# A change to a kernel

A Trainium2 kernel in raw Bass. Each change is traced through the code before it is run; then its result is given, and at the end why.

## The inputs

From the reference program:

~~~python
D_MODEL = 2048
BATCH = 1
SEQ = 256
DEPTH = 1
DEC_BATCH = 8
DEC_SEQ = 1
PAST_LEN = 2048
PAGE_SIZE = 128
POOL_WIDTH = D_MODEL // 2
POOL_WINDOWS = (2, 4, 8, 16)
N_POOL_GROUPS = len(POOL_WINDOWS)
POOL_GROUP = POOL_WIDTH // N_POOL_GROUPS
POOL_HIST = max(POOL_WINDOWS) - 1
CONV_WIDTH = D_MODEL // 2
CONV_K = 3
CONV_HIST = CONV_K - 1
D_FF = 4 * D_MODEL
IN_WIDTH = POOL_WIDTH + 3 * CONV_WIDTH + 2 * D_MODEL
N_ADA = 6
ALPHA = (2 * DEPTH) ** 0.25
BETA = (8 * DEPTH) ** -0.25
LN_EPS = 1e-5
kernel_name = "gated_pool_shortconv_deepnorm_adaln_step"
_drawn_inputs = setup_inputs
def setup_inputs(seed: int = 0) -> dict:
    key = jax.random.key(seed)
    ks = jax.random.split(key, 32)
    f32 = jnp.float32
    def nrm(k, shape, s):
        return jax.random.normal(k, shape, f32) * s
    d = {}
    d["x_prompt"] = nrm(ks[0], (BATCH, SEQ, D_MODEL), 1.0)
    d["x_sample"] = nrm(ks[1], (DEC_BATCH, DEC_SEQ, D_MODEL), 1.0)
    d["state_pool"] = nrm(ks[2], (DEPTH, DEC_BATCH, POOL_HIST, POOL_WIDTH), 1.0)
    d["state_conv"] = nrm(ks[3], (DEPTH, DEC_BATCH, CONV_HIST, CONV_WIDTH), 1.0)
    d["c_prompt"] = nrm(ks[4], (BATCH, D_MODEL), 1.0)
    d["c_sample"] = nrm(ks[5], (DEC_BATCH, D_MODEL), 1.0)
    d["w_ada"] = nrm(ks[6], (DEPTH, D_MODEL, N_ADA * D_MODEL), 0.3 * D_MODEL ** -0.5)
    d["b_ada"] = nrm(ks[7], (DEPTH, N_ADA * D_MODEL), 0.02)
    d["w_in"] = nrm(ks[8], (DEPTH, D_MODEL, IN_WIDTH), D_MODEL ** -0.5)
    d["pool_grp_w"] = nrm(ks[9], (DEPTH, N_POOL_GROUPS, POOL_GROUP, POOL_GROUP), POOL_GROUP ** -0.5)
    d["pool_scale"] = 1.0 + nrm(ks[10], (DEPTH, POOL_WIDTH), 0.1)
    d["conv_w"] = nrm(ks[11], (DEPTH, CONV_K, CONV_WIDTH), CONV_K ** -0.5)
    d["w_pool_up"] = nrm(ks[12], (DEPTH, POOL_WIDTH, D_MODEL), POOL_WIDTH ** -0.5)
    d["w_conv_up"] = nrm(ks[13], (DEPTH, CONV_WIDTH, D_MODEL), CONV_WIDTH ** -0.5)
    d["w_o"] = nrm(ks[14], (DEPTH, D_MODEL, D_MODEL), BETA * D_MODEL ** -0.5)
    d["ln1_g"] = 1.0 + nrm(ks[15], (DEPTH, D_MODEL), 0.05)
    d["ln1_b"] = nrm(ks[16], (DEPTH, D_MODEL), 0.02)
    d["w_ff1"] = nrm(ks[17], (DEPTH, D_MODEL, D_FF), D_MODEL ** -0.5)
    d["b_ff1"] = nrm(ks[18], (DEPTH, D_FF), 0.02)
    d["w_ff2"] = nrm(ks[19], (DEPTH, D_FF, D_MODEL), BETA * D_FF ** -0.5)
    d["b_ff2"] = nrm(ks[20], (DEPTH, D_MODEL), 0.02)
    d["ln2_g"] = 1.0 + nrm(ks[21], (DEPTH, D_MODEL), 0.05)
    d["ln2_b"] = nrm(ks[22], (DEPTH, D_MODEL), 0.02)
    return d
def setup_inputs(seed=0):
    import zlib
    import numpy as np
    out = dict(_drawn_inputs(seed))
    spreads = {}
    factors = {'pool_scale': 7.652, 'ln1_b': 2.88, 'b_ff1': 8.0, 'b_ff2': 8.0, 'ln2_b': 2.831}
    for name, (base, spread) in spreads.items():
        noise = np.random.default_rng([zlib.crc32(name.encode()), seed]).standard_normal(out[name].shape)
        drawn = base * np.exp(spread * noise) if base else spread * noise
        out[name] = __import__('jax').numpy.asarray(drawn.astype(out[name].dtype))
    for name, factor in factors.items():
        out[name] = (out[name] * factor).astype(out[name].dtype)
    return out
~~~

## The kernel

This version passes the check below. Parts that the changes do not touch are left out, as marked.

~~~python
from contextlib import ExitStack
import concourse.bass as bass
from concourse import mybir
F32 = mybir.dt.float32
F32R = mybir.dt.float32r
ALU = mybir.AluOpType
ACT = mybir.ActivationFunctionType
ds = bass.ds
P = 128
D = 2048
PROMPT = 256
NS = 8
TOK = PROMPT + NS
SEQS = 1 + NS
# ... lines 15 to 24 left out
UC = 512
MT = UC // P
US = KC * UC
RAW = 4
HL = 2
BANKS = 4
AR = 2
# ... lines 32 to 43 left out
T_WO = T_UP + 2 * NT
T_FF = T_WO + NT
# ... lines 46 to 55 left out
ROWS = 35
# ... lines 57 to 70 left out
C_ID, C_SEL = 0, 128
# ... lines 72 to 78 left out
def build_layer(nc, a, o):
    with ExitStack() as ctx:
        def sb(name, shape, dt=F32):
            return ctx.enter_context(nc.sbuf_tensor(name, shape, dt))
# ... lines 83 to 86 left out
        def sem(name):
            return ctx.enter_context(nc.semaphore(name))
        raw = sb("raw", [P, RAW, US])
# ... lines 90 to 93 left out
        ada_raw = sb("ada_raw", [P, AR, US])
# ... lines 95 to 105 left out
        G = sb("G", [P, 2 * NT, TOK])
# ... lines 107 to 112 left out
        ada_row = sb("ada_row", [P, UC])
# ... lines 114 to 118 left out
        rcol = sb("rcol", [P, 2])
        ident = cst[:, C_ID:C_ID + P]
# ... lines 121 to 127 left out
        def quad_slot(spare, k):
            t = slice(spare, spare + 8) if k else slice(0, 8)
            return Uf[:, t, :].rearrange("p t n -> p (t n)")[:, 0:US]
        slots = ada_raw[:, :, :].rearrange("p s (c n) -> p s c n", c=KC)
# ... lines 132 to 137 left out
        rstd, off = G[:, NT + 8, :], G[:, NT + 9, :]
# ... lines 139 to 142 left out
        row_f = ada_raw[0:ROWS, 0, :]
        row_r = overlay("row_r", [P, US], F32R, at_ada)[0:ROWS, :]
        row_hi = overlay("row_hi", [P, UC], F32R, at_row)[0:ROWS, :]
        table_one, table_d, stat_d, stat_l = (mask[:, i:i + 1] for i in range(4))
        g_part, b_part = slice(0, 3), slice(32, 35)
        stat_r = overlay("stat_r", [P, PROMPT], F32R, at_c)[0:ROWS, :]
        stat_hi, stat_t = Gr[:, NT + 4, 0:PROMPT], G[:, NT + 5, 0:PROMPT]
        y_rows = G[:, NT + 7, 0:NS * NT]
        std_rec = G[:, NT + 7, NS * NT:NS * NT + NS]
        pair, sum_x = Uf[:, 8:10, :], Uf[:, 10:12, :]
        early_sum, last_sum, off_sq, guess, var = (Uf[:, i, :] for i in (12, 13, 14, 15, 8))
        banks = ctx.enter_context(nc.psum_tensor("main", [P, BANKS, 512], F32))
        bank = [banks[:, i, :] for i in range(BANKS)]
        ps_ada = ctx.enter_context(nc.psum_tensor("ps_ada", [P, 512], F32))
        ps_adat = ctx.enter_context(nc.psum_tensor("ps_adat", [P, 512], F32))
        ps_a = ctx.enter_context(nc.psum_tensor("ps_a", [P, 512], F32))
        ps_b = ctx.enter_context(nc.psum_tensor("ps_b", [P, 512], F32))
# ... lines 160 to 176 left out
        psum_free = sem("psum_free")
# ... lines 178 to 197 left out
        avg_ready, ln_in, ln_mean, ln_d, ln_sq, ln_sums, ln_moment, ln_var, ln_std, ln_norm = (
            sem("avg_ready"), sem("ln_in"), sem("ln_mean"), sem("ln_d"), sem("ln_sq"), sem("ln_sums"),
            sem("ln_moment"), sem("ln_var"), sem("ln_std"), sem("ln_norm"))
        u2_coef, u2_hi_ready, u2_ready, res_ready, sum_zeroed = (
            sem("u2_coef"), sem("u2_hi_ready"), sem("u2_ready"), sem("res_ready"), sem("sum_zeroed"))
        r_ready, h_hi_ready, h_ready = sem("r_ready"), sem("h_hi_ready"), sem("h_ready")
        y_tiles, y_psum, y_by_act, y_by_dve = sem("y_tiles"), sem("y_psum"), sem("y_by_act"), sem("y_by_dve")
# ... lines 205 to 211 stand in the diff
        def vector_rows(name):
            src = a[name][0]
            return (src.rearrange("k (r n) -> (k r) n", n=P) if len(src.shape) == 2
                    else src.rearrange("(r n) -> r n", n=P))
        def rows(w):
# ... lines 217 to 225 left out
        gap_slot = [ada_raw[:, 0, :], ada_raw[:, 1, :], eight_flat(Uf, 0), eight_flat(Uf, 16),
                    eight_flat(PB, 8), eight_flat(PB, 16), eight_flat(PB, 24), eight_flat(PB, 0)]
        gap_slot += [gap_slot[k] for k in (0, 1, 4, 5)]
        gap_after = {8: 0, 9: 1, 10: 4, 11: 5}
        x_bank = [ps_a, ps_b]
        section_bank = [ps_a, ps_ada, ps_adat, ps_ada]
# ... lines 232 to 238 stand in the diff
            else:
                eng.wait_ge(y_by_act, by_act.index(k) + 1)
        def landed(n):
            return 16 * (n + 1)
        def slot_free(n):
# ... lines 244 to 254 left out
        def bank_free(t):
            return t + 1
        def pair_free(t):
            return t + BANKS - 1
        def half_cols(n):
            return slice(n % HU * HW, n % HU * HW + HW)
# ... lines 261 to 264 left out
        def _(sp):
            def load_main(s, n, src, size=US):
                sp.wait_ge(unit_split, slot_free(n))
                chunks = size // src.shape[-1]
                dst = raw[:, s, 0:size].rearrange("p (c n) -> p c n", c=chunks)
                sp.dma_start(dst, src).then_inc(raw_landed[s], 16)
            def load_ada(b, u, col):
                s = u % AR
                sp.wait_ge(ada_used, slot_free(ADA_UNITS * (b - 2) + u))
                sp.dma_start(ada_u[:, s], w_ada[u][:, :, ds(col, UC)]).then_inc(ada_landed[s], 16)
# ... lines 275 to 277 left out
            def load_quad(q, i, units):
                b, n0, spare = q * 4 + i, q * 16, 40 - q * 16
                for u in units:
                    if u < AR:
                        sp.wait_ge(ada_used, slot_free(ADA_UNITS * (b - 2) + u))
                        dst, landing = ada_raw[:, u, :], ada_landed[u]
# ... lines 284 to 288 left out
                    if i < 2:
                        col = ((SH1, SC1)[i] + q * 4 + 4) * P
                        sp.dma_start(by_chunk(dst), w_ada[u][:, :, col:col + UC]).then_inc(landing, 16)
# ... lines 292 to 297 left out
            def load_section_pair(b, j, k0, section):
                for u in range(j + 1 - AR, j + 1):
                    s = u % AR
                    sp.wait_ge(ada_used, slot_free(ADA_UNITS * (b - 2) + u))
                    sp.dma_start(ada_raw[:, s, :], section_rows(k0 + u, section)).then_inc(ada_landed[s], 16)
            def load_first(b, u):
                for h, tile in enumerate((SH1, SC1)):
# ... lines 305 to 307 left out
            def load_in(n):
                if n < 2 * HU:
                    load_main(n % RAW, n, w_half[n // HU][:, :, half_cols(n)])
                else:
                    load_main(n % RAW, n, w_in[0][:, :, n * UC:(n + 1) * UC])
            sp.dma_start(raw[0:SEQS - NS, 3, :], a["c_prompt"]).then_inc(c_landed, 16)
            sp.dma_start(raw[SEQS - NS:SEQS, 3, :], a["c_sample"]).then_inc(c_landed, 16)
            xp = a["x_prompt"][0].rearrange("(t p) n -> t p n", p=P)
            first = raw[:, 0, :].rearrange("p (c n) -> p c n", c=2)
# ... lines 317 to 320 left out
            sp.dma_start(first[:, :, 0:UC], w_half[0][:, :, 0:UC]).then_inc(half_landed, 16)
            for t in range(2):
                sp.dma_start(x_rows[:, t, X_FIRST * P:UC], xp[t][:, X_FIRST * P:UC]).then_inc(more_x_landed, 16)
            sp.dma_start(first[:, :, UC:HW], w_half[0][:, :, UC:HW]).then_inc(raw_landed[0], 16)
# ... lines 325 to 334 left out
            for t in range(2):
                sp.dma_start(x_rows[:, t, UC:D], xp[t][:, UC:D]).then_inc(rest_landed, 16)
# ... lines 337 to 347 left out
            def load_in_block(q, i):
                for j in range(4):
                    load_main(j, q * 16 + i * 4 + j, w_in[q][:, :, (i * 4 + j) * UC:(i * 4 + j + 1) * UC])
# ... lines 351 to 357 left out
            for i in range(4):
                for j in range(4):
                    load_main(j, i * 4 + 48 + j, w_in[3][:, :, (i * 4 + j) * UC:(i * 4 + j + 1) * UC])
# ... lines 361 to 364 left out
            def load_up(n, with_ada, first=False):
                if first:
                    load_section_pair(n + A_UP, 1, n * 4, SC2)
                for j in range(4):
                    load_main(j, n * 4 + U_UP + j, (w_pu if j < 2 else w_cu)[j % 2][:, :, ds(n * UC, UC)])
                    if with_ada and j % AR and not (first and j == 1):
                        load_section_pair(n + A_UP, j, n * 4, SC2)
            def load_wo(n):
                for j in range(4):
                    load_main(j, n * 4 + U_WO + j, w_o[j][:, :, ds(n * UC, UC)])
# ... lines 375 to 386 left out
            def load_ff1(q, i, j):
                load_main(j, q * 32 + i * 4 + U_FF + j, w_ff1[j][:, :, ds((q * 4 + i) * UC, UC)])
            def load_ff2(q):
                with sp.Fori(0, 4) as i:
                    for j in range(4):
                        load_main(j, q * 32 + i * 4 + U_FF + 16 + j,
                                  w_ff2[ds(q * 4 + j, 1)][0][:, :, ds(i * UC, UC)])
# ... lines 394 to 416 left out
                    load_ff1(0, i, j)
            load_ff2(0)
            with sp.Fori(1, 4) as q:
                with sp.Fori(0, 4) as i:
                    for j in range(4):
# ... lines 422 to 431 stand in the diff
        @block.gpsimd
        def _(pool):
            nc.gpsimd.memset(c_t[:, :, :], 0.0).then_inc(zeroed, 1)
            pool.wait_ge(first_landed[ADA_UNITS - 1], 16)
            for at, n, name in MORE_VECTORS:
# ... lines 437 to 442 left out
            g_tt, g_ts, g_cp = nc.gpsimd.tensor_tensor, nc.gpsimd.tensor_scalar, nc.gpsimd.tensor_copy
# ... lines 444 to 447 left out
            for k in range(CH):
                w = vec[:, V_CONV + PT * k:V_CONV + PT * (k + 1)].unsqueeze(2).to_broadcast([P, PT, NS])
                g_tt(hd[:, :, k], hd[:, :, k], w, ALU.mult)
            pool.drain()
            g_tt(hd[:, :, 0], hd[:, :, 0], hd[:, :, 1], ALU.add).then_inc(hist_ready, 1)
            pool.wait_ge(z_scaled, 1)
            def window(dst, src, first, step):
                g_tt(dst[:, first:PT, step:PROMPT], src[:, first:PT, step:PROMPT],
# ... lines 456 to 463 left out
            for g, s in enumerate(sums):
                two = slice(2 * g, 2 * g + 2)
                fix = cst[:, C_FIX + 16 * g:C_FIX + 16 * g + 16].unsqueeze(1).to_broadcast([P, 2, 16])
                g_tt(s[:, :, 0:16], s[:, :, 0:16], fix, ALU.mult)
                g_tt(s[:, :, PROMPT:TOK], B8[:, two, PROMPT:TOK], hist_sum[:, two, :], ALU.add)
            pool.drain()
            for g, s in enumerate(sums):
                two = slice(2 * g, 2 * g + 2)
                g_tt(A8[:, two, :], s, z8[:, two, :], ALU.subtract)
# ... lines 473 to 475 left out
            g_tt(U[:, POOL_LO:POOL_LO + PT, :], A8, U[:, POOL_HI:POOL_HI + PT, :].bitcast(F32),
# ... lines 477 to 496 left out
            g_tt(seq_tmp, sc2, per_seq(V_B1), ALU.mult)
            pool.drain()
            g_tt(sh2, sh2, seq_tmp, ALU.add)
            g_tt(sc2, sc2, per_seq(V_G1), ALU.mult)
            pool.drain().then_inc(u2_coef, 1)
            pool.wait_ge(section_ready, 4)
            g_ts(res_scale, vec[:, V_G1:V_G1 + NT], ALPHA, None, ALU.mult)
            g_ts(alpha_b, vec[:, V_B1:V_B1 + NT], ALPHA, None, ALU.mult)
            g_tt(res_bias, ga2, per_seq(V_BFF2), ALU.mult)
            pool.drain()
            g_tt(res_bias, res_bias, alpha_b.unsqueeze(2).to_broadcast([P, NT, SEQS]), ALU.add)
            pool.drain()
            for t in range(NT):
                g_ts(X[:, t, 0:PROMPT], G[:, t, 0:PROMPT], res_scale[:, t:t + 1], res_bias[:, t, 0:1],
                     ALU.mult, ALU.add)
            xs = X[:, :, PROMPT:TOK]
            g_tt(xs, G[:, 0:NT, PROMPT:TOK], res_scale.unsqueeze(2).to_broadcast([P, NT, NS]), ALU.mult)
            pool.drain()
            g_tt(xs, xs, res_bias[:, :, 1:SEQS], ALU.add)
            pool.drain().then_inc(res_ready, 1)
            pool.wait_ge(ada_used, section_used(3))
            nc.gpsimd.memset(ada_raw[:, 0, :], 0.0)
# ... lines 519 to 524 stand in the diff
            pool.wait_ge(part_done, done(U_FF + 3 * 32 + 15))
            nc.gpsimd.memset(sum_x, 0.0).then_inc(sum_zeroed, 1)
            pool.wait_ge(mask_ready, 1)
            pool.wait_ge(rows_landed, 6 * 16)
            for c in range(4):
                cols = slice(c * UC, (c + 1) * UC)
                g_cp(row_hi, row_f[:, cols])
                g_ts(row_f[:, cols], row_f[:, cols], table_one[0:ROWS], None, ALU.mult)
                pool.drain()
                g_ts(row_hi, row_hi.bitcast(F32), table_d[0:ROWS], None, ALU.mult)
                pool.drain()
                r = g_tt(row_r[:, cols], row_f[:, cols], row_hi.bitcast(F32), ALU.add)
                pool.drain()
            r.then_inc(rows_ready, 1)
            g_s = G[:, 0:NT, PROMPT:TOK]
            pool.wait_ge(ln_var, 2)
# ... lines 541 to 546 stand in the diff
            pool.drain()
            g_tt(y_rows.rearrange("p (s t) -> p t s", t=NT), g_s,
                 vec[:, V_B2:V_B2 + NT].unsqueeze(2).to_broadcast([P, NT, NS]), ALU.add).then_inc(ys_ready, 1)
        @block.scalar
        def _(act):
            def hi_part(s, nth, n, size=US):
                act.wait_ge(raw_landed[s], landed(nth))
                act.wait_ge(part_done, split_slot_free(n))
                nc.scalar.activation(w_hi[:, s % HL, 0:size], raw[:, s, 0:size], ACT.Copy).then_inc(hi_ready, 1)
# ... lines 556 to 562 left out
            def copy_row(g, b):
# ... lines 564 to 571 left out
                nc.scalar.copy(ada_row[:, :], ps_ada[:, :]).then_inc(row_copied, 1)
            def copy_samples(tiles, src):
                return nc.scalar.copy(X[:, tiles, PROMPT:TOK], src.rearrange("p (t s) -> p t s", s=NS))
            def copy_x(tiles):
                for t in tiles:
                    act.wait_ge(x_psum, t + 1)
                    src = bank[t][:, 0:PROMPT] if t < X_FIRST else x_bank[t % 2][:, 0:PROMPT]
                    if t in (X_FIRST, X_FIRST + 1):
                        src = ps_a[:, (t - X_FIRST) * PROMPT:(t - X_FIRST + 1) * PROMPT]
                    r = nc.scalar.copy(X[:, t, 0:PROMPT], src)
                    if t == 0:
                        r = copy_samples(slice(0, X_FIRST), bank[0][:, PROMPT:PROMPT + X_FIRST * NS])
                    if t == X_FIRST:
                        r = copy_samples(slice(X_FIRST, NT), ps_b[:, S_PS:S_PS + (NT - X_FIRST) * NS])
                    r.then_inc(x_ready, 1)
            def second_u():
# ... lines 588 to 593 left out
                nc.scalar.copy(U[:, 2:4, :], Uf[:, KC + 2:KC + 4, :]).then_inc(u_hi_ready, 1)
            def copy_scale_row():
                act.wait_ge(scale_rows, 1)
                act.wait_ge(vec_psum, 1)
                nc.scalar.copy(ada_row[:, 2 * P:UC], ps_scale[:, 2 * P:UC]).then_inc(scale_copied, 1)
# ... lines 599 to 603 left out
            def copy_shift_row():
                act.wait_ge(first_rows, 1)
                nc.scalar.copy(ada_row[:, 0:2 * P], ps_ada[:, 0:2 * P]).then_inc(row_copied, 1)
            def first_hi(p):
                hi, r = (w[:, 0, :].rearrange("p (c n) -> p c n", c=2)[:, :, p * 2 * P:(p + 1) * 2 * P]
                         for w in (w_hi, raw))
                nc.scalar.activation(hi, r, ACT.Copy).then_inc(half_hi, 1)
            def first_u(t):
                act.wait_ge(u_shifted, t + 1)
                nc.scalar.copy(U[:, t, :], Uf[:, KC + t, :]).then_inc(u_hi_ready, 1)
            def half_of(w, h):
                return w[:, 0, :].rearrange("p (c n) -> p c n", c=2)[:, :, h * UC:(h + 1) * UC]
# ... lines 616 to 626 left out
            nc.scalar.activation(half_of(w_hi, 1), half_of(raw, 1), ACT.Copy).then_inc(hi_ready, 1)
            for n in range(N_IN):
# ... lines 629 to 631 left out
                if n == 3:
                    act.wait_ge(hist_psum, 1)
                    nc.scalar.copy(vec[:, 0:P], ps_b[:, V_PS:V_PS + P])
                    nc.scalar.copy(vec[:, V_B2:V_ALL], ps_b[:, V_PS + P:V_PS + P + NT])
                    for g, w in enumerate(POOL_W):
                        nc.scalar.mul(hist_sum[:, 2 * g:2 * g + 2, :],
                                      ps_b[:, 2 * g * NS:2 * (g + 1) * NS].rearrange("p (t s) -> p t s", t=2), 1.0 / w)
                    nc.scalar.copy(hist_conv[:, :, :].rearrange("p t (k s) -> p t k s", k=CH),
# ... lines 640 to 689 left out
            def stage_state():
                act.wait_ge(state_psum, 1)
                nc.scalar.copy(zs[0:ALL_ROWS, 0:512], ps_a[0:ALL_ROWS, :]).then_inc(state_staged, 1)
                nc.scalar.copy(zs[0:ALL_ROWS, 512:1024], ps_b[0:ALL_ROWS, :]).then_inc(state_staged, 1)
# ... lines 694 to 713 left out
            def last_squares(l):
                act.wait_ge(u2_coef, 1)
                nc.scalar.activation(hist_sum[:, 0, 0:1], ones[:, 0:1], ACT.Sqrt)
# ... lines 717 to 730 left out
            def std(l):
                if l:
                    act.wait_ge(off_ready, 1)
                    act.wait_ge(mask_ready, 1)
                    nc.scalar.copy(stat_hi[g_part], off[g_part, 0:PROMPT])
                    nc.scalar.activation(stat_t[g_part], off[g_part, 0:PROMPT], ACT.Identity,
                                         scale=stat_l[g_part]).then_inc(off_parts, 1)
                act.drain()
                act.wait_ge(ln_var, l + 1)
                nc.scalar.activation(rstd, var, ACT.Sqrt).then_inc(ln_std, 1)
# ... lines 741 to 749 left out
            for t in range(KC):
# ... lines 751 to 755 left out
                nc.scalar.copy(U[:, t, :], Uf[:, KC + t, :]).then_inc(u2_hi_ready, 1)
            for k in range(2):
# ... lines 758 to 761 left out
                nc.scalar.copy(U[:, 8 + 2 * k:10 + 2 * k, :],
                               Uf[:, 12 + 2 * k:14 + 2 * k, :]).then_inc(u2_hi_ready, 1)
            for c in range(2, 4):
# ... lines 765 to 769 left out
                nc.scalar.copy(U[:, 8 * c:8 * c + 4, :], Uf[:, 8 * c + 4:8 * c + 8, :]).then_inc(u2_hi_ready, 1)
            def square(b, i):
# ... lines 772 to 775 left out
                nc.scalar.copy(H[:, 4 * i:4 * i + 4, :], r).then_inc(h_hi_ready, 1)
            def ff_quarter(q, first=False, last=False):
                for i in range(4):
                    for j in range(4):
                        if j == 3:
                            square(q * 4 + i + 1, i)
                        if first and i == 0 and j == 0:
                            continue
# ... lines 784 to 792 left out
                            for t in range(NT - MT):
                                scale_y(t)
            ff_quarter(0, first=True)
            with act.Fori(1, 3) as q:
                ff_quarter(q)
# ... lines 798 to 819 stand in the diff
        def _(dve):
            tt, ts, stt, cp = (nc.vector.tensor_tensor, nc.vector.tensor_scalar,
                               nc.vector.scalar_tensor_tensor, nc.vector.tensor_copy)
            def lo_part(s, n, size=US):
                dve.wait_ge(hi_ready, n + 1)
                tt(w_lo[:, s % HL, 0:size], raw[:, s, 0:size], w_hi[:, s % HL, 0:size].bitcast(F32),
                   ALU.subtract).then_inc(unit_split, 1)
            def take_ada(g, *tiles):
# ... lines 828 to 831 left out
                if len(tiles) == 2:
                    for k, tile in enumerate(tiles):
# ... lines 834 to 837 left out
                for k, tile in enumerate(tiles):
                    at = w - SEQS * (k + 1)
                    bias = vec[:, ds(tile + V_BADA, MT)].unsqueeze(2).to_broadcast([P, MT, SEQS])
                    part = ada[:, ds(tile, MT), :] if len(tiles) == 2 else src[:, :, at:at + SEQS]
                    r = tt(ada[:, ds(tile, MT), :], part, bias, ALU.add)
# ... lines 843 to 851 left out
            def split(hi, lo, value):
                dve.drain()
                cp(hi, value)
                dve.drain()
                return tt(lo, value, hi.bitcast(F32), ALU.subtract)
            def make_u(q):
                dve.drain()
                for k in range(KC):
                    t = q * KC + k
                    ts(Uf[:, ds(q * 8 + KC + k, 1), 0:PROMPT], X[:, ds(t, 1), 0:PROMPT],
                       ada[:, ds(t + SC1, 1), 0:1].rearrange("p a b -> p (a b)"),
                       ada[:, ds(t + SH1, 1), 0:1].rearrange("p a b -> p (a b)"), ALU.mult, ALU.add)
# ... lines 864 to 866 left out
                tt(s, X[:, ds(t, KC), PROMPT:TOK], ada[:, ds(t + SC1, KC), 1:SEQS], ALU.mult)
# ... lines 868 to 873 left out
            dve.sem_inc(psum_free, BANKS)
            dve.wait_ge(zeroed, 1)
            dve.wait_ge(c_t_psum, 1)
            cp(c_t[:, :, C_AT:C_AT + SEQS], ps_adat[:, 0:NT * SEQS].rearrange("p (t s) -> p t s", t=NT)).then_inc(c_t_ready, 1)
# ... lines 878 to 880 left out
            tt(stat_d, unit_row[32], unit_row[33], ALU.add)
# ... lines 882 to 884 left out
            for i in (34, 0, 1):
                tt(stat_d, stat_d, unit_row[i], ALU.subtract)
                dve.drain()
            tt(table_d, table_d, unit_row[34], ALU.add)
            tt(stat_d, stat_d, unit_row[2], ALU.add)
# ... lines 890 to 893 left out
            cp(vec[:, P:2 * P], ps_a[:, 0:P]).then_inc(vec_ready, 1)
            dve.drain()
            for t in (SC1, SC2):
                v = vec[:, V_BADA + t:V_BADA + t + NT]
                ts(v, v, 1.0, None, ALU.add)
            dve.drain()
            def lo_piece(n, p):
# ... lines 901 to 904 left out
                if n < 2 * HU:
                    cols = slice(p * 2 * P, (p + 1) * 2 * P)
                    lo, r, hi = (w.rearrange("p (c n) -> p c n", c=2)[:, :, cols]
                                 for w in (w_lo[:, n % HL, :], raw[:, n % RAW, :], w_hi[:, n % HL, :]))
                else:
                    cols = slice(p * P, (p + 1) * P)
                    lo, r, hi = (w.rearrange("p (c n) -> p c n", c=KC)[:, :, cols]
                                 for w in (w_lo[:, n % HL, :], raw[:, n % RAW, :], w_hi[:, n % HL, :]))
# ... lines 913 to 919 left out
            def scale_samples(t):
                return tt(Uf[:, KC + t:KC + t + 2, PROMPT:TOK], X[:, t:t + 2, PROMPT:TOK],
                          ada[:, SC1 + t:SC1 + t + 2, 1:SEQS], ALU.mult)
# ... lines 923 to 939 left out
            def take_first_shift():
# ... lines 941 to 944 left out
                for t in range(2):
                    dve.wait_ge(u_scaled, t + 1)
                    u = Uf[:, KC + t, 0:PROMPT]
                    ts(u, u, ada[:, SH1 + t, 0:1], None, ALU.add).then_inc(u_shifted, 1)
# ... lines 949 to 963 left out
            def half_block(n):
                if n == HU - 1:
                    take_second()
                for p in range(PAIRS):
# ... lines 968 to 971 left out
                    if n < HU:
                        cp(dst, src).then_inc(psum_free, 1)
                    else:
                        tt(dst, src, dst, ALU.add).then_inc(psum_free, 1)
# ... lines 976 to 1015 left out
            def in_block(q, i, steady=True):
                for j in range(4):
                    last = not steady and i == 3 and j == 3
                    lo_part((j + 1) % RAW, q * 16 + 4 * i + j + 1, GW if last else US)
                    for m in range(MT):
# ... lines 1021 to 1023 left out
                        tt(dst, bank[m][:, 0:TOK], dst, ALU.add).then_inc(psum_free, 1)
# ... lines 1025 to 1037 left out
            def first_tiles(n, tiles):
                for m in tiles:
                    dve.wait_ge(part_done, done(n, m))
                    cp(G[:, 4 * n + m - 32, :], bank[m][:, 0:TOK]).then_inc(psum_free, 1)
# ... lines 1042 to 1059 left out
            def pooled_out(g):
                dve.wait_ge(part_done, done(U_GRP + g))
                for m in range(2):
# ... lines 1063 to 1065 left out
                    r.then_inc(psum_free, 1)
# ... lines 1067 to 1093 left out
            def up_block(n, first=False):
                for j in range(4):
# ... lines 1096 to 1102 left out
                    for m in range(MT):
                        dve.wait_ge(part_done, done(n * 4 + U_UP + j, m))
                        g = G[:, ds(n * 4 + NT * (j // 2) + m, 1), :].rearrange("p a n -> p (a n)")
                        tt(g, bank[m][:, 0:TOK], g, ALU.mult).then_inc(psum_free, 1)
# ... lines 1107 to 1115 left out
            def add_gated(n, x0, gate):
                dve.drain()
                for m in range(MT):
# ... lines 1119 to 1122 left out
                    tt(small[:, m, :], bank[m][:, PROMPT:TOK], gt[:, 1:SEQS], ALU.mult).then_inc(psum_free, 1)
# ... lines 1124 to 1161 left out
            def last_gated(n, gate):
                dve.drain()
                for m in range(MT):
# ... lines 1165 to 1168 left out
                    stt(G[:, t, 0:PROMPT], bank[m][:, 0:PROMPT], gt[:, 0:1], G[:, t, 0:PROMPT],
                        ALU.mult, ALU.add).then_inc(psum_free, 1)
# ... lines 1171 to 1176 left out
            def norm(l):
# ... lines 1178 to 1189 left out
                stt(var, ps_b[:, 0:TOK], EPS, off_sq, ALU.add, ALU.subtract).then_inc(ln_var, 1)
            def finish_rstd(l):
                dve.wait_ge(ln_std, l + 1)
# ... lines 1193 to 1198 left out
            def normalise(t, n, cols):
                w = cols.stop - cols.start
                dve.drain()
                return tt(G[:, t:t + n, cols], G[:, t:t + n, cols],
                          rstd[:, cols].unsqueeze(1).to_broadcast([P, n, w]), ALU.mult)
# ... lines 1204 to 1215 left out
            prompt, sample, every = slice(0, PROMPT), slice(PROMPT, TOK), slice(0, TOK)
            def sample_u2():
# ... lines 1218 to 1222 left out
                tt(s, g, sc, ALU.mult)
# ... lines 1224 to 1264 left out
            def ff_quarter(q, first=False, last=False):
                for i in range(4):
                    for j in range(4):
                        if j == 2:
                            for m in range(MT):
# ... lines 1270 to 1272 left out
                                r = ts(PB[:, H_LO + t, :], bank[m][:, 0:TOK], bias, 0.0, ALU.add, ALU.max)
                                r.then_inc(psum_free, 1)
# ... lines 1275 to 1277 left out
                        if first and i == 0 and j == 0:
                            continue
# ... lines 1280 to 1299 left out
                            if i == 3 and j == 0:
                                early_norm(1, 2)
            ff_quarter(0, first=True)
            with dve.Fori(1, 3) as q:
                ff_quarter(q)
            ff_quarter(3, last=True)
# ... lines 1306 to 1326 stand in the diff
            def three(out, w, x_hi, x_lo, start, stop):
                wh, wl = w
                mm(out, wh, x_hi, start=start, stop=False)
                mm(out, wh, x_lo, start=False, stop=False)
                return mm(out, wl, x_hi, start=False, stop=stop)
            def w_of(s, c, m, width=UC):
                cols = slice(c * width + m * P, c * width + (m + 1) * P)
                return w_hi[:, s, cols], w_lo[:, s, cols]
            def tile_of(tensor, t):
                return tensor[:, ds(t, 1), :].rearrange("p a n -> p (a n)")
            def unit(j, n, t0, hi, lo, first=True, last=True, early=None, pieces=None):
                if not pieces:
                    pe.wait_ge(unit_split, split_done(n))
                for m in range(MT):
# ... lines 1341 to 1344 left out
                    if first:
                        pe.wait_ge(psum_free, bank_free(t0 + m))
                    for c in range(KC):
                        r = three(bank[m][:, 0:TOK], w_of(j % HL, c, m), tile_of(hi[0], hi[1] + c),
                                  tile_of(lo[0], lo[1] + c), first and c == 0, last and c == KC - 1)
                    r.then_inc(part_done, 1)
            def four_chunks(u, w, at=C_AT, first=True, last=True):
                for j in range(KC):
                    r = mm(ps_ada[32 * j:32 * j + 32, :], c_t[:, KC * u + j, ds(at, 32)], w[:, j, :],
                           start=first and u == 0, stop=last and u == ADA_UNITS - 1)
                return r
            def hist_sums(tiles):
                for t in tiles:
                    g = C_HIST + NS * (t // 2)
                    mm(ps_b[:, NS * t:NS * (t + 1)], hist[0:NS * HIST, t * P:(t + 1) * P],
                       cst[0:NS * HIST, g:g + NS], start=True, stop=True)
            def hist_turn(tiles):
                for t in tiles:
                    c0 = PT * NS + NS * CH * t
                    r = nc.tensor.transpose(ps_b[:, c0:c0 + NS * CH], hist[0:NS * CH, (PT + t) * P:(PT + t + 1) * P],
                                            ident[0:NS * CH, 0:NS * CH])
                r.then_inc(hist_psum, 1)
            def first_half_unit(u, h):
# ... lines 1368 to 1371 left out
                cols = slice(h * 2 * P, (h + 1) * 2 * P)
                for j in range(KC):
                    out = ps_scale if h else ps_ada
                    r = mm(out[32 * j:32 * j + 32, cols], c_t[:, KC * u + j, C_AT:C_AT + 32],
                           first_ada[0][u][:, j, cols], start=u == 0, stop=u == ADA_UNITS - 1)
                if u == ADA_UNITS - 1:
                    r.then_inc(scale_rows if h else first_rows, 1)
            def first_turn(h):
# ... lines 1380 to 1383 left out
                for m in (2 * h, 2 * h + 1):
                    r = mm(ps_adat[:, SEQS * m:SEQS * (m + 1)], ada_row[:, m * P:(m + 1) * P],
# ... lines 1386 to 1396 left out
            def half_unit(n):
# ... lines 1398 to 1402 left out
                for p in range(PAIRS):
                    pe.wait_ge(lo_pieces, PAIRS * n + p + 1)
                    if PAIRS * n + p >= 2:
                        pe.wait_ge(psum_free, pair_free(PAIRS * n + p))
# ... lines 1407 to 1409 left out
                    for k, (e, c) in enumerate(order):
                        if n == 0 and p == 0 and k == 2:
                            pe.wait_ge(u_ready, 1)
                        r = three(bank[p % 2 * 2 + e][:, 0:TOK], w_of(n % HL, c, 2 * p + e, HW), U[:, 2 * h + c, :],
# ... lines 1414 to 1417 left out
            def section_unit(i, k, w):
                blocks = w.rearrange("p (t j s) -> p j t s", j=KC, s=BLOCK)
                for j in range(KC):
                    r = mm(section_bank[i][BLOCK * j:BLOCK * j + BLOCK, :], c_t[:, k, C_AT:C_AT + BLOCK], blocks[:, j],
# ... lines 1422 to 1500 left out
            nc.tensor.transpose(ps_a[:, 0:P], ada_row[:, 0:P], ident).then_inc(vec_psum, 1)
# ... lines 1502 to 1546 left out
            for m in range(MT):
                pe.wait_ge(lo_pieces, PAIRS * n + m + 1)
                if m % 2 == 0:
                    pe.wait_ge(psum_free, pair_free(PAIRS * n + m // 2))
# ... lines 1551 to 1576 left out
            for g in range(4):
                pe.wait_ge(unit_split, split_done(U_GRP + g))
                for m in range(2):
                    t = 2 * g + m
                    pe.wait_ge(psum_free, bank_free(T_GRP + t))
# ... lines 1582 to 1588 left out
            for t in range(PT):
                b, cols = (ps_a, ps_b)[t // 4], slice(t % 4 * P, t % 4 * P + P)
# ... lines 1591 to 1608 left out
            def pe_early_mean(l):
                pe.wait_ge(ln_in, 2 * l + 1)
                mm(ps_a[:, 0:TOK], ones, early_sum, start=True, stop=True).then_inc(ln_mean, 1)
            def pe_early_moment(l):
                pe.wait_ge(ln_sums, 3 * l + 1)
                mm(ps_b[:, 0:TOK], ones, G[:, NT, :], start=True, stop=False)
# ... lines 1615 to 1628 left out
            def last_mean(l):
                pe.wait_ge(ln_in, 2 * l + 2)
                pe.wait_ge(section_ready, 3)
                mm(ps_adat[:, 0:TOK], ones, last_sum, start=True, stop=False)
            def full_mean(l):
                pe.wait_ge(ln_d, LN_D * (l + 1))
                mm(ps_adat[:, 0:TOK], ones, G[:, NT - 1, :], start=False, stop=True).then_inc(ln_mean, 1)
            def last_moment(l, k):
                pe.wait_ge(ln_sums, 3 * l + 2 + k)
                r = mm(ps_b[:, 0:TOK], ones, G[:, 2 * NT - 4 + 2 * k, :], start=False, stop=k == 1)
# ... lines 1639 to 1652 left out
            def first_chunks(n, t0):
                pe.wait_ge(unit_split, split_done(n))
                for c in range(KC):
                    pe.wait_ge(u2_ready, c + 1)
                    for m in range(MT):
                        if c == 0:
                            pe.wait_ge(psum_free, bank_free(t0 + m))
                        r = three(bank[m][:, 0:TOK], w_of(0, c, m), U[:, c, :], U[:, KC + c, :], c == 0, False)
                        if c == KC - 1:
                            r.then_inc(part_done, 1)
            def ff1_block(q, i, gap={}):
                first_chunks(q * 32 + i * 4 + U_FF, q * 32 + i * 4 + T_FF)
                for j in range(1, 4):
# ... lines 1666 to 1668 left out
                    unit(j, q * 32 + i * 4 + U_FF + j, q * 32 + i * 4 + T_FF, (U, 8 * j), (U, 8 * j + KC), False, j == 3)
            def ff2_block(q, i, early={}):
                for j in range(4):
                    pe.wait_ge(h_ready, q * 4 + j + 1)
                    unit(j, q * 32 + i * 4 + U_FF + 16 + j, q * 32 + i * 4 + T_FF + 16, (H, KC * j), (H, H_LO + KC * j),
# ... lines 1674 to 1689 left out
            ff2_block(3, 3, early={0: lambda: pe_early_mean(1), 3: lambda: pe_early_moment(1)})
            def put_y(k):
                t, c = y_part[k]
                for m in range(MT):
                    nc.tensor.matmul(y_bank[k][:, m * P:(m + 1) * P], X[:, MT * c + m, t * P:(t + 1) * P], ident,
# ... lines 1695 to 1727 stand in the diff
_INS = ["x_prompt", "x_sample", "state_pool", "state_conv", "c_prompt", "c_sample", "w_ada", "b_ada", "w_in",
        "pool_grp_w", "pool_scale", "conv_w", "w_pool_up", "w_conv_up", "w_o", "ln1_g", "ln1_b", "w_ff1", "b_ff1",
        "w_ff2", "b_ff2", "ln2_g", "ln2_b"]
_OUTS = {"y_prompt": (1, PROMPT, D), "y_sample": (NS, 1, D), "new_pool_prompt": (1, 1, HIST, D // 2),
         "new_conv_prompt": (1, 1, CH, D // 2), "new_pool_sample": (1, NS, HIST, D // 2),
         "new_conv_sample": (1, NS, CH, D // 2)}
def constants(np):
# ... lines 1735 to 1738 left out
    for g, w in enumerate(POOL_W):
# ... lines 1740 to 1757 left out
~~~

## The check

Each version is built for the chip and then run in the instruction-level simulator with its race detector on. The run must end, and the outputs must be finite and agree with the reference within bounds. A version can fail by a data race, a semaphore race, a deadlock, NaN or inf, wrong values, a read of memory that it has not written, or a refusal by the build. The simulator fills memory that was never written with NaN and refuses most reads of bytes that still belong to an earlier tile.

## Change 1, to the kernel above

~~~diff
--- before.py
+++ after.py
@@ -205,7 +205,8 @@
         mask_ready, rows_landed, rows_ready = sem("mask_ready"), sem("rows_landed"), sem("rows_ready")
         off_ready, off_parts, std_part, stat_zero, stat_rows = (
             sem("off_ready"), sem("off_parts"), sem("std_part"), sem("stat_zero"), sem("stat_rows"))
-        col_psum, col_ready, std_inv = sem("col_psum"), sem("col_ready"), sem("std_inv")
+        col_psum, col_std, col_ready, std_inv = sem("col_psum"), sem("col_std"), sem("col_ready"), sem("std_inv")
+        shift_landed = sem("shift_landed")
         ys_ready, ys_psum, ys_copied = sem("ys_ready"), sem("ys_psum"), sem("ys_copied")
         state_out, stage_out, y_out = sem("state_out"), sem("stage_out"), sem("y_out")
         more_vec = G[:, 0:2, :]
@@ -232,7 +233,10 @@
         ps_scale = bank[2]
         y_bank = bank + [ps_a[:, :], ps_adat[:, :], ps_b[:, :], ps_ada[:, :]]
         y_part = [(0, 0), (1, 0), (0, 1), (1, 1), (0, 2), (1, 2), (0, 3), (1, 3)]
-        by_act, by_dve = [0, 2, 4, 6], [1, 3, 5, 7]
+        by_act, by_dve = [5, 6, 7], [4, 0, 1, 2, 3]
+        y_order = by_dve + by_act
+        y_stores = [4, 0, 1, 2, 5, 3, 6]
+        shift_rows = ada_raw[:, 1, :]
         def wait_y_copied(eng, k):
             if k in by_dve:
                 eng.wait_ge(y_by_dve, by_dve.index(k) + 1)
@@ -422,10 +426,9 @@
                         load_ff1(q, i, j)
                 load_ff2(q)
             yp = o["y_prompt"][0].rearrange("(t p) n -> t p n", p=P)
-            for k, (t, c) in enumerate(y_part):
+            for k in y_stores:
+                t, c = y_part[k]
                 cols = slice(c * UC, (c + 1) * UC)
-                if k == by_act[-1]:
-                    continue
                 wait_y_copied(sp, k)
                 sp.dma_start(yp[t][:, cols], raw[:, t, cols]).then_inc(y_out, 16)
             sp.wait_ge(y_out, 9 * 16)
@@ -519,6 +522,7 @@
             nc.gpsimd.memset(stat_r.bitcast(F32), 0.0)
             pool.drain().then_inc(stat_zero, 1)
             pool.wait_ge(stat_zero, 1)
+            pool.dma_start(shift_rows, a["ln2_b"][0].partition_broadcast(P)).then_inc(shift_landed, 16)
             for i, name in enumerate(("ln2_g", "ln2_b")):
                 for r in range(32 * i, 32 * i + 3):
                     pool.dma_start(ada_raw[r:r + 1, 0, :], a[name]).then_inc(rows_landed, 16)
@@ -541,6 +545,11 @@
             g_tt(g_s, g_s, off[:, PROMPT:TOK].unsqueeze(1).to_broadcast([P, NT, NS]), ALU.subtract)
             pool.drain()
             g_tt(g_s, g_s, vec[:, V_G2:V_G2 + NT].unsqueeze(2).to_broadcast([P, NT, NS]), ALU.mult)
+            pool.drain()
+            pool.wait_ge(std_part, 1)
+            g_ts(stat_hi[b_part], stat_hi[b_part].bitcast(F32), stat_d[b_part], None, ALU.mult)
+            pool.drain()
+            g_tt(stat_r[b_part], stat_hi[b_part].bitcast(F32), stat_t[b_part], ALU.add).then_inc(stat_rows, 1)
             pool.wait_ge(std_inv, 1)
             pool.drain()
             g_tt(g_s, g_s, std_rec.unsqueeze(1).to_broadcast([P, NT, NS]), ALU.mult)
@@ -798,22 +807,24 @@
             ff_quarter(3, last=True)
             last_squares(1)
             std(1)
+            act.wait_ge(col_psum, 1)
+            nc.scalar.activation(rcol[:, :], ps_ada[:, 0:2], ACT.Sqrt).then_inc(col_std, 1)
             act.drain()
+            nc.scalar.copy(stat_hi[b_part], rstd[b_part, 0:PROMPT])
             nc.scalar.activation(stat_t[b_part], rstd[b_part, 0:PROMPT], ACT.Identity,
                                  scale=stat_l[b_part]).then_inc(std_part, 1)
             act.wait_ge(col_ready, 1)
             for k in by_act:
                 t, c = y_part[k]
-                act.wait_ge(y_psum, k + 1)
+                act.wait_ge(y_psum, y_order.index(k) + 1)
                 nc.scalar.activation(raw[:, t, c * UC:(c + 1) * UC], y_bank[k], ACT.Identity,
                                      scale=rcol[:, t:t + 1]).then_inc(y_by_act, 1)
-                if k == 4:
-                    act.wait_ge(ys_psum, 1)
-                    nc.scalar.copy(raw[:, 2, 0:P], bank[0][:, 0:P]).then_inc(ys_copied, 1)
             t, c = y_part[by_act[-1]]
             act.wait_ge(y_by_act, len(by_act))
             act.dma_start(o["y_prompt"][0].rearrange("(t p) n -> t p n", p=P)[t][:, c * UC:(c + 1) * UC],
                           raw[:, t, c * UC:(c + 1) * UC]).then_inc(y_out, 16)
+            act.wait_ge(ys_psum, 1)
+            nc.scalar.copy(raw[:, 2, 0:P], bank[0][:, 0:P]).then_inc(ys_copied, 1)
             act.wait_ge(ys_copied, 1)
             act.dma_start(o["y_sample"].rearrange("s o (t f) -> (s o t) f", f=P), raw[:, 2, 0:P]).then_inc(y_out, 16)
         @block.vector
@@ -1306,21 +1317,21 @@
             norm(1)
             dve.wait_ge(stat_zero, 1)
             dve.wait_ge(off_parts, 1)
-            stt(stat_r[g_part], stat_hi[g_part].bitcast(F32), stat_d[g_part], stat_t[g_part], ALU.mult, ALU.add)
-            dve.wait_ge(ln_std, 2)
-            cp(stat_hi[b_part], rstd[b_part, 0:PROMPT])
-            nc.vector.reciprocal(std_rec, rstd[:, PROMPT:TOK]).then_inc(std_inv, 1)
+            stt(stat_r[g_part], stat_hi[g_part].bitcast(F32), stat_d[g_part], stat_t[g_part],
+                ALU.mult, ALU.add).then_inc(stat_rows, 1)
+            dve.wait_ge(col_std, 1)
+            nc.vector.reciprocal(rcol[:, :], rcol[:, :]).then_inc(col_ready, 1)
             dve.drain()
-            dve.wait_ge(std_part, 1)
-            stt(stat_r[b_part], stat_hi[b_part].bitcast(F32), stat_d[b_part], stat_t[b_part],
-                ALU.mult, ALU.add).then_inc(stat_rows, 1)
-            dve.wait_ge(col_psum, 1)
-            nc.vector.reciprocal(rcol[:, :], ps_ada[:, 0:2]).then_inc(col_ready, 1)
-            dve.drain()
+            dve.wait_ge(shift_landed, 16)
             for k in by_dve:
                 t, c = y_part[k]
-                dve.wait_ge(y_psum, k + 1)
-                ts(raw[:, t, c * UC:(c + 1) * UC], y_bank[k], rcol[:, t:t + 1], None, ALU.mult).then_inc(y_by_dve, 1)
+                cols = slice(c * UC, (c + 1) * UC)
+                dve.wait_ge(y_psum, y_order.index(k) + 1)
+                stt(raw[:, t, cols], y_bank[k], rcol[:, t:t + 1], shift_rows[:, cols],
+                    ALU.mult, ALU.add).then_inc(y_by_dve, 1)
+                if k == by_dve[0]:
+                    dve.wait_ge(ln_std, 2)
+                    nc.vector.reciprocal(std_rec, rstd[:, PROMPT:TOK]).then_inc(std_inv, 1)
         @block.tensor
         def _(pe):
             mm = nc.tensor.matmul
@@ -1695,33 +1706,40 @@
                                      start=m == 0, stop=False, is_transpose=True)
             def finish_y(k):
                 t, c = y_part[k]
-                mm(y_bank[k], stat_r[:, t * P:(t + 1) * P], row_r[:, c * UC:(c + 1) * UC],
+                part = slice(0, ROWS) if k in by_act else g_part
+                mm(y_bank[k], stat_r[part, t * P:(t + 1) * P], row_r[part, c * UC:(c + 1) * UC],
                    start=False, stop=True).then_inc(y_psum, 1)
+            def put_freed(k):
+                pe.wait_ge(psum_free, bank_free(T_FF + 4 * 32 + k))
+                put_y(k)
             last_mean(1)
             pe.wait_ge(y_tiles, NT - MT)
             put_y(4)
             full_mean(1)
             last_moment(1, 0)
             last_moment(1, 1)
-            for k in range(BANKS):
-                pe.wait_ge(psum_free, bank_free(T_FF + 4 * 32 + k))
-                put_y(k)
+            put_freed(0)
+            put_freed(1)
             pe.wait_ge(ln_var, 2)
-            put_y(5)
-            pe.wait_ge(ln_std, 2)
             for t in range(2):
-                r = mm(ps_ada[:, t:t + 1], rstd[0:1, t * P:(t + 1) * P], ident[0:1, 0:1], start=True, stop=True)
+                r = mm(ps_ada[:, t:t + 1], var[0:1, t * P:(t + 1) * P], ident[0:1, 0:1], start=True, stop=True)
             r.then_inc(col_psum, 1)
             pe.wait_ge(rows_ready, 1)
             pe.wait_ge(stat_rows, 1)
-            for k in range(6):
+            finish_y(4)
+            finish_y(0)
+            finish_y(1)
+            for k in (2, 3):
+                put_freed(k)
                 finish_y(k)
+            put_y(5)
             pe.wait_ge(y_tiles, NT)
             put_y(6)
-            finish_y(6)
-            pe.wait_ge(col_ready, 1)
+            pe.wait_ge(col_std, 1)
             put_y(7)
-            finish_y(7)
+            pe.wait_ge(stat_rows, 2)
+            for k in by_act:
+                finish_y(k)
             wait_y_copied(pe, 0)
             pe.wait_ge(ys_ready, 1)
             nc.tensor.transpose(bank[0][:, 0:P], y_rows, ident).then_inc(ys_psum, 1)
~~~

### Trace

1. Hunks in order.
   - Semaphores: `col_std` and `shift_landed` are new.
   - Tables: `by_act = [5, 6, 7]`, `by_dve = [4, 0, 1, 2, 3]`, `y_order`, `y_stores` and `shift_rows = ada_raw[:, 1, :]`.
   - SP: stores follow `y_stores`.
   - Pool: one broadcast DMA into `shift_rows`. The b-part of `stat_r` is now formed here, ending with an increment of `stat_rows`.
   - ACT: square root of `ps_ada[:, 0:2]` into `rcol`, the copy of `rstd` into `stat_hi[b_part]`, and `ys_psum` moved to the end.
   - DVE: the g-part `stt` now increments `stat_rows`; then reciprocal of `rcol`, fused scale and shift, and `std_rec` after the first part.
   - PE: columns come from `var`, `put_freed` is added, finishes are reordered, and `stat_rows` is awaited at 1 and at 2.

2. Table arithmetic. `y_order` is 4, 0, 1, 2, 3, 5, 6, 7. PE finishes 4, 0, 1, then 2 and 3 in the loop, then 5, 6, 7. So `y_psum` reaches 1 to 8 in exactly the order that `y_order.index(k) + 1` expects. SP stores seven parts, ACT stores part 7 and the sample, giving nine completions against `sp.wait_ge(y_out, 9 * 16)`. The counts agree.

3. New DMA into `ada_raw[:, 1, :]`. Does anything still use that slot? The source `a["ln2_b"][0]` has 2048 floats, and US is 4 × 512 = 2048, so shapes match. `row_r`, an overlay of `[P, US]` at `at_ada`, covers slot 0 only. The last earlier users of slot 1 are section loads. Pool has already passed `pool.wait_ge(section_ready, 4)` and `pool.wait_ge(ada_used, section_used(3))`. The bodies defining those counts are left out, but four taken sections is the visible gate. The only reader, DVE, has `dve.wait_ge(shift_landed, 16)`, the full increment of one DMA.

4. `rcol` chain. PE writes `ps_ada[:, 0:2]` from `var[0:1, ...]` after `pe.wait_ge(ln_var, 2)`, whose increment sits on the `stt` that writes `var`. ACT waits `col_psum`, writes `rcol`, and increments `col_std`. DVE waits for it, inverts in place, increments `col_ready`, and drains before its own reads. ACT waits `col_ready`. Then `put_y(7)` overwrites `ps_ada` only after `pe.wait_ge(col_std, 1)`, so the PSUM reader has finished. Each link has its wait.

5. PSUM banks of the other parts. `y_bank[5]` is `ps_adat` and `y_bank[6]` is `ps_b`; both are filled after `ln_var` is 2, and `ps_b` is read by the very instruction that posts it. Banks 0 to 3 have `put_freed` with `bank_free`. The DVE frees for the last block come before `norm(1)`, so postponing banks 2 and 3 creates no cycle.

6. Operand legality. The DVE output `stt` reads one PSUM tensor, a `[P, 1]` scalar and one SBUF tensor, which the PSUM rule of one PSUM tensor input allows. Pool's new instructions use `stat_hi`, `stat_t`, `stat_d` and `stat_r`, all SBUF. The b-part starts at partition 32. `finish_y` with `g_part` contracts partitions 0 to 2 on both operands.

7. Values. For `by_dve`, the product omits the b rows and the bias enters as `shift_rows` after scaling. For `by_act`, all 35 rows enter and the b row times the standard deviation is scaled by its inverse. Both express the same normalised output with `ln2_b` added.

8. Semaphore `stat_rows`. Which increments exist now? DVE: `stt(stat_r[g_part], ...).then_inc(stat_rows, 1)`. Pool: `g_tt(stat_r[b_part], ...).then_inc(stat_rows, 1)`. PE: `pe.wait_ge(stat_rows, 1)` before `finish_y(4)`, and `pe.wait_ge(stat_rows, 2)` before the last three. The first wait is meant for the g rows, since `finish_y(4)` reads only `stat_r[g_part]`.

9. Can Pool's increment come first? Its predecessors are `pool.wait_ge(ln_var, 2)` and `pool.wait_ge(std_part, 1)`. `std_part` comes from ACT after `off_parts`, `ln_var`, `col_psum` and its own square roots. `col_psum` comes from PE after `ln_var` 2, before PE waits on `stat_rows`. The last DVE event required by that chain is the end of `norm(1)`'s variance step. The g-part `stt` comes after `norm(1)` on DVE. The `col_std` wait orders DVE behind ACT, not ACT behind the `stt`.

10. Does another edge order them? Pool's `std_inv` wait stands after its `stat_rows` increment, so it cannot help. ACT's `col_ready` wait stands after it posts `std_part`. Nothing in Pool's visible path waits for the DVE g-part. Hence either 0→1 increment can release PE. If Pool's is first, PE reads `stat_r[g_part]` without order against DVE's write. The Trainium skill's architecture page says that engines run in parallel and synchronise only through semaphores, so likely timing supplies no edge. The previous code had a single increment after both parts; that property is gone.

11. Remaining places. ACT's `stat_hi[b_part]` copy precedes the `stat_t` activation carrying `std_part`, and the Trainium skill's PSUM page describes the ScalarE queue as strict FIFO; Pool waits on that increment. Pool drains between its in-place multiply and the add. Sample path: `wait_y_copied(pe, 0)` asks `y_by_dve` for 2, which of PE's finishes needs only `finish_y(4)` and `finish_y(0)`. Pool's `std_inv` needs DVE's first part, which needs `stat_rows` 1 and `rows_ready`, posted earlier by Pool. No cycle appears.

12. Weighing. The buffers, banks and counts hold on the printed lines. The fault is `stat_rows`: two engines increment it, unordered, and a wait for 1 can be met by either. It exists on every run for a detector that judges order rather than luck. A data race on `stat_r[g_part]` is its consequence and ranks second. The forecast is a semaphore race at PE's `stat_rows` wait.

Verdict before the run: it fails with a semaphore race (chance of passing: 9 in 100).

### Result

The version failed with a semaphore race.

~~~text
SemaphoreRace: Pool (I-903) increments semaphore 218:stat_rows from 1 to 2 and is not ordered after PE (I-12139)'s wait for it >= 1, which can be met by DVE (I-4385) (incremented it to 1) and also by this update: on hardware the wait may pass after either.
~~~

## Trying a fix

Step 10 found this fault. Pool I-903 is the b-part `g_tt`, DVE I-4385 the g-part `stt`, and PE I-12139 the wait for `stat_rows` at 1. A Pool wait for DVE's increment supplies the missing order and keeps both thresholds.

~~~diff
--- before.py
+++ after.py
@@ -548,4 +548,5 @@
             pool.drain()
             pool.wait_ge(std_part, 1)
+            pool.wait_ge(stat_rows, 1)
             g_ts(stat_hi[b_part], stat_hi[b_part].bitcast(F32), stat_d[b_part], None, ALU.mult)
             pool.drain()
~~~

Pool cannot post its increment before DVE's has arrived, so the 0 to 1 step is DVE's alone, and Pool's comes after the increment that PE counted. The new wait closes no cycle: the g-part `stt` needs only `norm(1)`, `stat_zero` and `off_parts`, none of them behind this Pool line. Counts and space stay. The remaining risk is a hidden race on slot 1 of `ada_raw`, whose earlier users are partly left out. Chance of passing: 85 in 100.

The patched version passed the check.

The pass confirms that Pool's added wait removes the race and closes no cycle, and the check met no race on slot 1 of `ada_raw`; the patched version was not run on a chip. The patch cures the fault and keeps the change. It gives up one overlap: Pool's first b-part multiply now also waits for DVE's g-part, although a wait before the last `g_tt` would do. The printed lines show no other place to mend.

## Why change 1 failed

For a wait for at least a count, an increment that the wait did not count is safe when it is ordered after the wait, or after the increments that the wait counted. This rule is settled from the tools' source.

Before change 1, DVE incremented `stat_rows` once, after both parts, so any release of PE meant that both were written.

A chip could be harmed: if Pool came first, PE could multiply `stat_r[g_part]` before DVE wrote it.

The trace in hindsight. The forecast was right. Steps 8 to 10 decided it, and they hold. The counts recompute: `y_order` is 4, 0, 1, 2, 3, 5, 6, 7, and seven SP stores plus two from ACT make nine. The data race on `stat_r[g_part]`, ranked second, is gone in the patched version, since PE's wait for 1 can be met by DVE alone. That version's pass also settles for the check the doubts of steps 3, 5 and 11. Step 3 rested partly on the left-out lines that define `section_used` and post `section_ready`; step 5 on the left-out lines of `norm` and on those of DVE's `ff_quarter`, where the last block's banks are freed.

To carry over. When a change splits one producer's signal between two engines on the same semaphore, check for each intermediate wait whether the other engine's increment could meet it, by tracing whether that increment is ordered after the wait or after the increments that the wait counts.
